# A change to a kernel

A Trainium2 kernel in Tile for eight cores. Each change is traced through the code before it is run; then its result is given, and at the end why.

## The inputs

From the reference program:

~~~python
D_MODEL = 2048
BATCH = 1
SEQ = 512
DEPTH = 1
DIFF_HEADS = 8
DIFF_D = 64
NSA_HEADS = 8
NSA_KV = 2
NSA_GROUP = NSA_HEADS // NSA_KV
NSA_DK = 128
NSA_DV = 128
CMP_LEN = 32
CMP_STRIDE = 16
CMP_HIDDEN = 256
SLC_LEN = 64
SLC_TOPK = 16
WINDOW = 512
N_BUCKETS = 32
MAX_DISTANCE = 128
D_FF = 5632
CONV_W = 3
Q_BLOCK = 128
EPS = 1e-6
NEG = -1e30
FORCE = 1e30
TINY = 1e-30
DIFF_QK = DIFF_HEADS * 2 * DIFF_D
DIFF_V = DIFF_HEADS * 2 * DIFF_D
NSA_Q = NSA_HEADS * NSA_DK
NSA_K = NSA_KV * NSA_DK
NSA_V = NSA_KV * NSA_DV
N_GATES = NSA_HEADS * 3
SPLIT_SIZES = (DIFF_QK, DIFF_QK, DIFF_V, NSA_Q, NSA_K, NSA_V, NSA_K, NSA_V, NSA_K, NSA_V, N_GATES)
IN_COLS = 2 * DIFF_QK + DIFF_V + NSA_Q + 3 * (NSA_K + NSA_V) + N_GATES
MIX_WIDTH = DIFF_HEADS * 2 * DIFF_D + NSA_HEADS * NSA_DV
kernel_name = 'hybrid_diffattn_nsa_convglu_block'
_drawn_inputs = setup_float32
def setup_float32(seed: int = 0) -> dict:
    key = jax.random.key(0)
    ks = jax.random.split(key, 24)
    f32 = jnp.float32
    def nrm(k, shape, scale):
        return jax.random.normal(k, shape, f32) * scale
    def gain(k, shape):
        return 1.0 + 0.05 * jax.random.normal(k, shape, f32)
    return {
        'x': nrm(ks[0], (BATCH, SEQ, D_MODEL), 1.0),
        'pre_mix_norm': gain(ks[1], (DEPTH, D_MODEL)),
        'w_in': nrm(ks[2], (DEPTH, D_MODEL, IN_COLS), D_MODEL ** -0.5),
        'lambda_q1': nrm(ks[3], (DEPTH, DIFF_D), 0.1),
        'lambda_k1': nrm(ks[4], (DEPTH, DIFF_D), 0.1),
        'lambda_q2': nrm(ks[5], (DEPTH, DIFF_D), 0.1),
        'lambda_k2': nrm(ks[6], (DEPTH, DIFF_D), 0.1),
        'diff_subln': gain(ks[7], (DEPTH, 2 * DIFF_D)),
        'cmp_pos_k': nrm(ks[8], (DEPTH, CMP_LEN, NSA_DK), 0.1),
        'cmp_pos_v': nrm(ks[9], (DEPTH, CMP_LEN, NSA_DV), 0.1),
        'cmp_k_w1': nrm(ks[10], (DEPTH, CMP_LEN * NSA_DK, CMP_HIDDEN), (CMP_LEN * NSA_DK) ** -0.5),
        'cmp_k_w2': nrm(ks[11], (DEPTH, CMP_HIDDEN, NSA_DK), CMP_HIDDEN ** -0.5),
        'cmp_v_w1': nrm(ks[12], (DEPTH, CMP_LEN * NSA_DV, CMP_HIDDEN), (CMP_LEN * NSA_DV) ** -0.5),
        'cmp_v_w2': nrm(ks[13], (DEPTH, CMP_HIDDEN, NSA_DV), CMP_HIDDEN ** -0.5),
        'rel_bias': nrm(ks[14], (N_BUCKETS, DIFF_HEADS + NSA_HEADS), 0.5),
        'w_out': nrm(ks[15], (DEPTH, MIX_WIDTH, D_MODEL), MIX_WIDTH ** -0.5),
        'post_mix_norm': gain(ks[16], (DEPTH, D_MODEL)),
        'pre_ffn_norm': gain(ks[17], (DEPTH, D_MODEL)),
        'w_up': nrm(ks[18], (DEPTH, D_MODEL, 2 * D_FF), D_MODEL ** -0.5),
        'conv_w': nrm(ks[19], (DEPTH, CONV_W, 2 * D_FF), CONV_W ** -0.5),
        'conv_b': nrm(ks[20], (DEPTH, 2 * D_FF), 0.01),
        'w_down': nrm(ks[21], (DEPTH, D_FF, D_MODEL), D_FF ** -0.5),
        'post_ffn_norm': gain(ks[22], (DEPTH, D_MODEL)),
    }
def setup_float32(seed=0):
    import zlib
    import numpy as np
    out = dict(_drawn_inputs(seed))
    spreads = {}
    factors = {'lambda_q2': 8.0, 'cmp_pos_k': 8.0, 'conv_b': 6.92}
    for name, (base, spread) in spreads.items():
        noise = np.random.default_rng([zlib.crc32(name.encode()), seed]).standard_normal(out[name].shape)
        drawn = base * np.exp(spread * noise) if base else spread * noise
        out[name] = __import__('jax').numpy.asarray(drawn.astype(out[name].dtype))
    for name, factor in factors.items():
        out[name] = (out[name] * factor).astype(out[name].dtype)
    return out
def setup_inputs():
    return {k: jnp.asarray(v).astype(jnp.bfloat16) for k, v in setup_float32(0).items()}
~~~

## The kernel

This version passes the check below.

~~~python
import math
import numpy as np
import ml_dtypes
import concourse.bass as bass
from concourse import mybir
BF = mybir.dt.bfloat16
F32 = mybir.dt.float32
AF = mybir.ActivationFunctionType
OP = mybir.AluOpType
AX = mybir.AxisListType
GROUPS = [list(range(8))]
ALL = ("core_a", "core_b", "hbm")
D = 2048
EPS = 1e-6
TINY = 1e-30
GC = math.sqrt(2.0 / math.pi)
NEG = -1e30
LAM_INIT = 0.8 - 0.6 * math.exp(-0.0)
def input_shard_spec():
    return {
        "w_down": (None, None, ALL),
        "w_out": (None, None, ALL),
        "post_mix_norm": (None, ALL),
        "pre_ffn_norm": (None, ALL),
        "post_ffn_norm": (None, ALL),
        "cmp_k_w1": (None, "hbm", None),
        "cmp_v_w1": (None, "hbm", None),
    }
def _bucket_table():
    n = np.arange(512)
    nf = np.maximum(n, 1).astype(np.float32)
    large = 16 + (np.log(nf / np.float32(16)) / np.float32(math.log(8.0)) * np.float32(16)).astype(np.int32)
    large = np.minimum(large, 31)
    b = np.where(n < 16, n, large)
    e = np.zeros((33, 640), np.float32)
    for t in range(640):
        delta = 511 - t
        if delta < 0:
            e[32, t] = 1.0
        else:
            e[b[delta], t] = 1.0
    return e
def kernel(tc, ins, outs):
    nc = tc.nc
    bf16 = ml_dtypes.bfloat16
    out = outs[0]
    ident_d = nc.inline_tensor(np.eye(128, dtype=np.float32).astype(bf16), name="ident_c")
    identf_d = nc.inline_tensor(np.eye(128, dtype=np.float32), name="identf_c")
    flip_d = nc.inline_tensor(np.eye(128, dtype=np.float32)[::-1].copy().astype(bf16), name="flip_c")
    onehot_d = nc.inline_tensor(_bucket_table().astype(bf16), name="onehot_c")
    q = np.arange(512)
    c_end = np.arange(31) * 16 + 31
    cm = (c_end[None, :] <= q[:, None]).astype(np.float32).reshape(4, 128, 31).transpose(1, 0, 2)
    cmask_d = nc.inline_tensor(np.ascontiguousarray(cm), name="cmask_c")
    def ag(dst, src, pattern, stream):
        with tc.collective(replica_groups=GROUPS, shared_outs=[dst], sems=1, stream=stream) as cc:
            (recv,) = cc.sems
            inc = cc.remote_dma_broadcast_einops(dst, src, remote_sem=recv, repeat=pattern)
            cc.wait_inc(recv, inc, acquire=[dst])
    from contextlib import ExitStack
    es = ExitStack()
    with es:
        per = es.enter_context(tc.sbuf_pool(name="per", bufs=1))
        psa = es.enter_context(tc.psum_pool(name="psa", bufs=4))
        psb = es.enter_context(tc.psum_pool(name="psb", bufs=4))
        dram = es.enter_context(tc.tile_pool(name="dram", bufs=1, space=bass.MemoryType.DRAM))
        def bank_a(shape, dt=F32):
            return psa.tile(shape, dt, name="a", tag="a")
        def bank_b(shape, dt=F32):
            return psb.tile(shape, dt, name="b", tag="b")
        pid = nc.sync.partition_id()
        r4 = pid % 4
        grp = pid // 4
        x = ins["x"]
        w_in = ins["w_in"]
        ident = per.tile([128, 128], BF, name="ident")
        identf = per.tile([128, 128], F32, name="identf")
        flip = per.tile([128, 128], BF, name="flip")
        onehot = per.tile([33, 640], BF, name="onehot")
        cmask = per.tile([128, 4, 31], F32, name="cmask")
        onesf = per.tile([128, 128], F32, name="onesf")
        mhalf = per.tile([128, 4], F32, name="mhalf")
        wout = per.tile([128, 16, 256], BF, name="wout")
        wu = per.tile([128, 16, 1408], BF, name="wu")
        xres = per.tile([128, 4, 256], BF, name="xres")
        g1b = per.tile([128, 256], BF, name="g1b")
        g2b = per.tile([128, 256], BF, name="g2b")
        g3b = per.tile([128, 256], BF, name="g3b")
        dqT = per.tile([128, 512], BF, name="dqT")
        dkT = per.tile([128, 512], BF, name="dkT")
        nqT = per.tile([128, 512], BF, name="nqT")
        dv = per.tile([128, 4, 128], BF, name="dv")
        gates = per.tile([128, 4, 3], F32, name="gates")
        kvx = per.tile([128, 8, 512], BF, name="kvx")
        cxx = per.tile([128, 8, 64], BF, name="cxx")
        w2 = per.tile([128, 2, 2, 128], BF, name="w2")
        bt = [per.tile([128, 512], F32, name="bt%d" % h) for h in range(2)]
        vs = per.tile([128, 4, 128], BF, name="vs")
        vw = per.tile([128, 4, 128], BF, name="vw")
        kcT = per.tile([128, 31], BF, name="kcT")
        vc = per.tile([31, 128], BF, name="vc")
        pcT = per.tile([32, 4, 128], BF, name="pcT")
        ssx = per.tile([128, 4], F32, name="ssx")
        rs = per.tile([128, 4], F32, name="rs")
        rsh = per.tile([128, 4], F32, name="rsh")
        rsb = per.tile([128, 512], F32, name="rsb")
        gcol = per.tile([128, 18], F32, name="gcol")
        convc = per.tile([128, 4, 12], F32, name="convc")
        neglam = per.tile([128, 1], F32, name="neglam")
        coef = per.tile([128, 4, 4], F32, name="coef")
        posT = per.tile([128, 2, 2, 16], F32, name="posT")
        hid = per.tile([128, 2, 2, 31], BF, name="hid")
        pa_ = ExitStack()
        pb_ = ExitStack()
        p1 = pa_.enter_context(tc.sbuf_pool(name="p1", bufs=1))
        p1b = pb_.enter_context(tc.sbuf_pool(name="p1b", bufs=1, side="right"))
        E = mybir.EngineType
        with tc.manual_schedule(engines={E.PE, E.DVE, E.Activation, E.SP}):
            xr = [p1.tile([128, D], BF, name="xr%d" % t) for t in range(4)]
            wA = p1.tile([128, 16, 512], BF, name="wA")
            scr = p1.tile([128, D], BF, name="scr")
            grow = p1.tile([17, 128], BF, name="grow")
            prow = p1.tile([64, 128], BF, name="prow")
            tabs = p1.tile([33, 2], BF, name="tabs")
            rrow = p1.tile([2, 640], BF, name="rrow")
            hank = [p1.tile([128, 512], BF, name="hank%d" % h) for h in range(2)]
            lamp = p1.tile([128, 2, 64], F32, name="lamp")
            dgf = p1.tile([128, 4, 128], F32, name="dgf")
            xT = p1b.tile([128, 16, 512], BF, name="xT")
            wB = p1b.tile([128, 16, 260], BF, name="wB")
            w1 = p1b.tile([128, 2, 16, 256], BF, name="w1")
            exch = p1b.tile([128, 512], BF, name="exch")
            cxo = p1b.tile([128, 64], BF, name="cxo")
            cmpT = p1b.tile([128, 512], BF, name="cmpT")
            blk = p1b.tile([128, 31, 16], BF, name="blk")
            pos_sel = p1b.tile([128, 16], F32, name="pos_sel")
            crow = p1b.tile([11, 4, 128], BF, name="crow")
            lamv = p1b.tile([128, 4, 64], BF, name="lamv")
            lams = p1b.tile([128, 2], F32, name="lams")
            rdram = dram.tile([2, 640], BF, name="rdram")
            nc.sync.dma_start(out=ident[:], in_=ident_d[:, :])
            nc.sync.dma_start(out=grow[0:16, :], in_=ins["pre_mix_norm"][0, :].rearrange("(k p) -> k p", p=128))
            nc.sync.dma_start(out=grow[16:17, :], in_=ins["diff_subln"][0:1, :])
            for t in range(4):
                nc.sync.dma_start(out=xr[t][:], in_=x[0, t * 128:(t + 1) * 128, :])
            def load_w(dst, c0, n, k0, k1, src0):
                nc.sync.dma_start(
                    out=dst[:, k0:k1, c0:c0 + n],
                    in_=w_in[0, k0 * 128:k1 * 128, bass.ds(src0, n)].rearrange("(k p) c -> p k c", p=128))
            cmp_col = 4096 + (r4 // 2) * 256 + grp * 128
            swa_col = 4608 + r4 * 256 + grp * 128
            for k0 in range(0, 16, 4):
                load_w(wA, 0, 128, k0, k0 + 4, cmp_col)
                load_w(wA, 128, 128, k0, k0 + 4, swa_col)
                load_w(wA, 256, 128, k0, k0 + 4, pid * 128)
                load_w(wA, 384, 128, k0, k0 + 4, 1024 + pid * 128)
            gpid = nc.gpsimd.partition_id()
            nc.vector.memset(tabs[32:33, :], NEG)
            nc.gpsimd.dma_start(out=tabs[0:32, 0:1], in_=ins["rel_bias"][:, bass.ds(gpid, 1)])
            nc.gpsimd.dma_start(out=tabs[0:32, 1:2], in_=ins["rel_bias"][:, bass.ds(gpid + 8, 1)])
            nc.gpsimd.dma_start(out=onehot[:], in_=onehot_d[:, :])
            nc.gpsimd.dma_start(out=identf[:], in_=identf_d[:, :])
            nc.gpsimd.dma_start(out=prow[0:32, :], in_=ins["cmp_pos_k"][0])
            nc.gpsimd.dma_start(out=prow[32:64, :], in_=ins["cmp_pos_v"][0])
            nc.gpsimd.dma_start(out=flip[:], in_=flip_d[:, :])
            for i, nm in enumerate(("lambda_q1", "lambda_k1", "lambda_q2", "lambda_k2")):
                nc.gpsimd.dma_start(out=lamv[:, i, :], in_=ins[nm][0:1, :].broadcast_to([128, 64]))
            for (dst, src) in ((crow[:, 0:3, :], ins["conv_w"][0]), (crow[:, 3:4, :], ins["conv_b"])):
                s3 = src.rearrange("j (a c) -> j a c", a=2)
                for a in range(2):
                    nc.gpsimd.dma_start(out=dst[a * 5:a * 5 + 5], in_=s3[:, a, bass.ds(gpid * 704, 640)].rearrange("j (i p) -> i j p", p=128))
                nc.gpsimd.dma_start(out=dst[10:11].rearrange("i j (a p) -> i j a p", a=2), in_=s3[:, :, bass.ds(gpid * 704 + 640, 64)].rearrange("j a (i p) -> i j a p", p=64))
            nc.vector.memset(onesf[:], 1.0)
            nc.vector.memset(mhalf[:], -0.5)
            nc.vector.memset(cxo[:, 62:64], 0.0)
            def w1_load(h):
                nc.sync.dma_start(out=w1[:, h // 2, (h % 2) * 8:(h % 2) * 8 + 8, :],
                                  in_=ins["cmp_v_w1" if h >= 2 else "cmp_k_w1"][0, (h % 2) * 1024:(h % 2) * 1024 + 1024, :].rearrange("(l p) h -> p l h", p=128))
            tp = bank_b([128, 18], BF)
            nc.tensor.transpose(tp[:, 0:17], grow[:], ident[0:17, 0:17])
            nc.vector.tensor_copy(gcol[:, 0:17], tp[:, 0:17])
            nc.vector.tensor_scalar(out=gcol[:, 17:18], in0=gcol[:, 16:17], scalar1=1.0 - LAM_INIT, scalar2=None, op0=OP.mult)
            for t in range(4):
                for kb in range(4):
                    tp = bank_b([128, 4, 128], BF)
                    for j in range(4):
                        k = kb * 4 + j
                        nc.tensor.transpose(tp[:, j, :], xr[t][:, k * 128:(k + 1) * 128], ident[:])
                    if kb % 2 == 0:
                        nc.vector.tensor_tensor(
                            out=xT[:, kb * 4:kb * 4 + 4, t * 128:(t + 1) * 128], in0=tp[:],
                            in1=gcol[:, kb * 4:kb * 4 + 4].unsqueeze(2).broadcast_to([128, 4, 128]), op=OP.mult)
                    else:
                        for j in range(4):
                            k = kb * 4 + j
                            nc.scalar.activation(xT[:, k, t * 128:(t + 1) * 128], tp[:, j, :], AF.Copy, scale=gcol[:, k:k + 1])
            acc = [bank_a([128, 512]) for _ in range(4)]
            def pass1(k0, k1):
                for k in range(k0, k1):
                    for c in range(4):
                        nc.tensor.matmul(acc[c][:], wA[:, k, c * 128:(c + 1) * 128], xT[:, k, :], start=k == 0, stop=k == 15)
            pass1(0, 4)
            for h0, hn in ((0, 512), (512, 128)):
                tp = bank_b([2, 512])
                nc.tensor.matmul(tp[:, 0:hn], tabs[:], onehot[:, h0:h0 + hn], start=True, stop=True)
                nc.vector.tensor_copy(rrow[:, h0:h0 + hn], tp[:, 0:hn])
            for k0 in range(0, 16, 8):
                load_w(wB, 0, 128, k0, k0 + 8, 3072 + pid * 128)
            w1_load(0)
            nc.sync.dma_start(out=rdram[:], in_=rrow[:])
            w1_load(1)
            for h in range(2):
                src = rdram[h:h + 1, :]
                hk = bass.AP(src.tensor, src.offset, [[1, 128], [1, 512]])
                nc.sync.dma_start(out=hank[h][:], in_=hk)
            w1_load(2)
            w1_load(3)
            for k0 in range(0, 16, 8):
                load_w(wB, 128, 128, k0, k0 + 8, 2048 + pid * 128)
                load_w(wB, 256, 3, k0, k0 + 8, 5632 + pid * 3)
            nc.sync.dma_start(out=cmask[:], in_=cmask_d[:, :, :])
            nc.sync.dma_start(out=w2[:, 0, :, :], in_=ins["cmp_k_w2"][0].rearrange("(h p) c -> p h c", p=128))
            nc.sync.dma_start(out=w2[:, 1, :, :], in_=ins["cmp_v_w2"][0].rearrange("(h p) c -> p h c", p=128))
            for k0 in range(0, 16, 2):
                nc.sync.dma_start(out=wout[:, k0:k0 + 2, :], in_=ins["w_out"][0, k0 * 128:(k0 + 2) * 128, :].rearrange("(k p) c -> p k c", p=128))
            nc.sync.dma_start(out=xres[:], in_=x[0, :, bass.ds(pid * 256, 256)].rearrange("(t p) c -> p t c", p=128))
            nc.sync.dma_start(out=g1b[:], in_=ins["post_mix_norm"][0:1, :].broadcast_to([128, 256]))
            nc.sync.dma_start(out=g2b[:], in_=ins["pre_ffn_norm"][0:1, :].broadcast_to([128, 256]))
            nc.sync.dma_start(out=g3b[:], in_=ins["post_ffn_norm"][0:1, :].broadcast_to([128, 256]))
            wup = ins["w_up"][0].rearrange("k (a c) -> k a c", a=2)
            for k in range(16):
                rows = slice(k * 128, (k + 1) * 128)
                for a in range(2):
                    nc.sync.dma_start(out=wu[:, k, a * 704:a * 704 + 448], in_=wup[rows, a, bass.ds(pid * 704, 448)])
                nc.sync.dma_start(out=wu[:, k, :].rearrange("p (a c) -> p a c", a=2)[:, :, 448:704],
                                  in_=wup[rows, :, bass.ds(pid * 704 + 448, 256)])
            for t in range(4):
                nc.scalar.activation(scr[:], xr[t][:], AF.Square, accum_out=ssx[:, t:t + 1])
            pass1(4, 12)
            tp = bank_b([128, 64], BF)
            nc.tensor.transpose(tp[:], prow[:], ident[0:64, 0:64])
            nc.vector.tensor_copy(posT[:], tp[:].rearrange("p (a b l) -> p a b l", a=2, b=2))
            vpid = nc.vector.partition_id()
            nc.vector.tensor_copy(pos_sel[:], posT[:].rearrange("p a b l -> p (a b) l")[:, bass.ds(vpid % 4, 1), :].rearrange("p a l -> p (a l)"))
            nc.vector.tensor_scalar(out=rs[:], in0=ssx[:], scalar1=1.0 / D, scalar2=EPS, op0=OP.mult, op1=OP.add)
            nc.gpsimd.tensor_tensor(out=rs[:], in0=rs[:], in1=mhalf[:], op=OP.pow)
            nc.vector.tensor_scalar(out=rsh[:], in0=rs[:], scalar1=0.5, scalar2=None, op0=OP.mult)
            for t in range(4):
                nc.vector.tensor_scalar(out=dgf[:, t, :], in0=identf[:], scalar1=rs[:, t:t + 1], scalar2=None, op0=OP.mult)
            pass1(12, 15)
            rp = bank_b([128, 512])
            for t in range(4):
                nc.tensor.matmul(rp[:, t * 128:(t + 1) * 128], onesf[:], dgf[:, t, :], start=True, stop=True)
            nc.vector.tensor_copy(rsb[:], rp[:])
            pass1(15, 16)
            tpid = nc.tensor.partition_id()
            kvsel = (tpid // 2) % 2
            tgrp = tpid // 4
            nc.vector.tensor_tensor(out=exch[:], in0=acc[1][:], in1=rsb[:], op=OP.mult)
            ag(kvx[:], exch[:], "R p f -> S p R f", "kv")
            nc.vector.scalar_tensor_tensor(out=dqT[:], in0=acc[2][:], scalar=0.125, in1=rsb[:], op0=OP.mult, op1=OP.mult)
            nc.vector.tensor_tensor(out=dkT[:], in0=acc[3][:], in1=rsb[:], op=OP.mult)
            nc.vector.tensor_tensor(out=cmpT[:], in0=acc[0][:], in1=rsb[:], op=OP.mult)
            c3 = cmpT[:].rearrange("p (c l) -> p c l", l=16)
            nc.vector.tensor_tensor(
                out=blk[:], in0=c3[:, bass.ds(vpid % 2, 31), :],
                in1=pos_sel[:].unsqueeze(1).broadcast_to([128, 31, 16]), op=OP.add)
            nqp = bank_a([128, 512])
            for k in range(16):
                nc.tensor.matmul(nqp[:], wB[:, k, 0:128], xT[:, k, :], start=k == 0, stop=k == 15)
            for h in range(2):
                tp = bank_b([128, 512])
                nc.tensor.matmul(tp[:], flip[:], hank[h][:], start=True, stop=True)
                nc.scalar.copy(bt[h][:], tp[:])
            nc.vector.scalar_tensor_tensor(out=nqT[:], in0=nqp[:], scalar=128.0 ** -0.5, in1=rsb[:], op0=OP.mult, op1=OP.mult)
            nc.vector.tensor_tensor(out=lamp[:], in0=lamv[:, 0:4:2, :], in1=lamv[:, 1:4:2, :], op=OP.mult)
            nc.vector.tensor_reduce(out=lams[:], in_=lamp[:], axis=AX.X, op=OP.add)
            tp = bank_b([128, 4, 12], BF)
            for j in range(4):
                nc.tensor.transpose(tp[:, j, 0:11], crow[:, j, :], ident[0:11, 0:11])
            nc.vector.tensor_copy(convc[:, :, 0:11], tp[:, :, 0:11])
        pa_.close()
        at = es.enter_context(tc.sbuf_pool(name="at", bufs=2, reuse_waits="tile"))
        hpre = at.tile([128, 2, 62], F32, name="hpre", bufs=1)
        hsq = at.tile([128, 2, 62], F32, name="hsq", bufs=1)
        lc = at.tile([128, 4, 31], F32, name="lc", bufs=1)
        cneg = at.tile([128, 4, 31], F32, name="cneg", bufs=1)
        pc = at.tile([128, 4, 32], BF, name="pc", bufs=1)
        cst = at.tile([128, 3, 4], F32, name="cst", bufs=1)
        nc.gpsimd.tensor_scalar(out=cneg[:], in0=cmask[:], scalar1=1.0, scalar2=-NEG, op0=OP.subtract, op1=OP.mult)
        nc.scalar.activation(lams[:], lams[:], AF.Exp)
        nc.vector.tensor_scalar(out=lams[:, 0:1], in0=lams[:, 0:1], scalar1=LAM_INIT, scalar2=None, op0=OP.add)
        nc.vector.tensor_tensor(out=neglam[:], in0=lams[:, 1:2], in1=lams[:, 0:1], op=OP.subtract)
        nc.vector.memset(coef[:, :, 0:1], 1.0)
        nc.vector.tensor_copy(coef[:, :, 1:2], neglam[:].unsqueeze(1).broadcast_to([128, 4, 1]))
        def compress():
            hp = bank_b([128, 2, 32])
            for h in range(2):
                for l in range(16):
                    nc.tensor.matmul(hp[:, h, 0:31], w1[:, bass.ds(kvsel, 1), l, h * 128:(h + 1) * 128].rearrange("p a m -> p (a m)"),
                                     blk[:, :, l], start=l == 0, stop=l == 15)
            nc.vector.tensor_copy(cxo[:, 0:62].rearrange("p (h c) -> p h c", h=2), hp[:, :, 0:31])
            ag(cxx[:], cxo[:], "R p f -> S p R f", "cx")
        def dv_mm(t):
            dvp = bank_b([128, 132])
            for k in range(16):
                nc.tensor.matmul(dvp[:, 0:131], xT[:, k, t * 128:(t + 1) * 128], wB[:, k, 128:259], start=k == 0, stop=k == 15)
            nc.scalar.activation(dv[:, t, :], dvp[:, 0:128], AF.Copy, scale=rs[:, t:t + 1])
            nc.scalar.activation(gates[:, t, :], dvp[:, 128:131], AF.Tanh, scale=rsh[:, t:t + 1])
        def kv(i, c0, n):
            return kvx[:].rearrange("p (g i) f -> p g i f", g=2)[:, bass.ds(tgrp, 1), i, c0:c0 + n].rearrange("p g f -> p (g f)")
        ggrp = gpid // 4
        def gate_fin(t0, t1):
            nc.vector.tensor_scalar(out=gates[:, t0:t1, :], in0=gates[:, t0:t1, :], scalar1=0.5, scalar2=0.5, op0=OP.mult, op1=OP.add)
            nc.vector.tensor_copy(coef[:, t0:t1, 2:4], gates[:, t0:t1, 1:3])
        def kv_prep():
            for (src, dst) in ((1, vs), (3, vw)):
                tp = bank_b([128, 4, 128], BF)
                for t in range(4):
                    nc.tensor.transpose(tp[:, t, :], kv(src, t * 128, 128), ident[:])
                nc.scalar.copy(dst[:], tp[:])
        def cmp_kv():
            c4 = cxx[:].rearrange("p (g a b) f -> p g a b f", g=2, a=2)
            nc.gpsimd.tensor_tensor(out=hpre[:], in0=c4[:, bass.ds(ggrp, 1), :, 0, 0:62].rearrange("p g a f -> p (g a) f"), in1=c4[:, bass.ds(ggrp, 1), :, 1, 0:62].rearrange("p g a f -> p (g a) f"), op=OP.add)
            nc.gpsimd.tensor_tensor(out=hsq[:], in0=hpre[:], in1=hpre[:], op=OP.mult)
            nc.gpsimd.tensor_scalar(out=hsq[:], in0=hsq[:], scalar1=GC * 0.044715, scalar2=GC, op0=OP.mult, op1=OP.add)
            nc.gpsimd.tensor_tensor(out=hsq[:], in0=hsq[:], in1=hpre[:], op=OP.mult)
            nc.scalar.activation(hsq[:], hsq[:], AF.Tanh)
            nc.gpsimd.tensor_scalar(out=hsq[:], in0=hsq[:], scalar1=0.5, scalar2=0.5, op0=OP.mult, op1=OP.add)
            nc.gpsimd.tensor_tensor(out=hid[:].rearrange("p a h c -> p a (h c)"), in0=hsq[:], in1=hpre[:], op=OP.mult)
            cp = bank_b([128, 32])
            for h in range(2):
                nc.tensor.matmul(cp[:, 0:31], w2[:, 0, h, :], hid[:, 0, h, :], start=h == 0, stop=h == 1)
            nc.vector.tensor_copy(kcT[:], cp[:, 0:31])
            cp = bank_b([31, 128])
            for h in range(2):
                nc.tensor.matmul(cp[:], hid[:, 1, h, :], w2[:, 1, h, :], start=h == 0, stop=h == 1)
            nc.vector.tensor_copy(vc[:], cp[:])
        def cmp_att():
            lp = bank_b([128, 4, 32])
            for t in range(4):
                nc.tensor.matmul(lp[:, t, 0:31], nqT[:, t * 128:(t + 1) * 128], kcT[:], start=True, stop=True)
            nc.vector.tensor_tensor(out=lc[:], in0=lp[:, :, 0:31], in1=cneg[:], op=OP.add)
            nc.vector.tensor_reduce(out=cst[:, 0, :], in_=lc[:], axis=AX.X, op=OP.max)
            nc.vector.tensor_tensor(out=lc[:], in0=lc[:], in1=cst[:, 0, :].unsqueeze(2).broadcast_to([128, 4, 31]), op=OP.subtract)
            nc.scalar.activation(lc[:], lc[:], AF.Exp)
            nc.vector.tensor_tensor(out=lc[:], in0=lc[:], in1=cmask[:], op=OP.mult)
            nc.vector.tensor_reduce(out=cst[:, 1, :], in_=lc[:], axis=AX.X, op=OP.add)
            nc.vector.tensor_scalar(out=cst[:, 1, :], in0=cst[:, 1, :], scalar1=TINY, scalar2=None, op0=OP.max)
            nc.vector.reciprocal(out=cst[:, 1, :], in_=cst[:, 1, :])
            nc.vector.tensor_tensor(out=cst[:, 2, :], in0=cst[:, 1, :], in1=gates[:, :, 0], op=OP.mult)
            nc.vector.tensor_tensor(out=pc[:, :, 0:31], in0=lc[:], in1=cst[:, 2, :].unsqueeze(2).broadcast_to([128, 4, 31]), op=OP.mult)
        def cmp_tr():
            tp = bank_b([32, 4, 128], BF)
            for t in range(4):
                nc.tensor.transpose(tp[0:31, t, :], pc[:, t, 0:31], ident[:])
            nc.vector.tensor_copy(pcT[0:31], tp[0:31])
        att = [dict() for _ in range(4)]
        def scores(t, h):
            nk = (t + 1) * 128
            qs = slice(t * 128, (t + 1) * 128)
            A = att[t]
            lsum = at.tile([128, 2], F32, name="lsum%d" % h)
            nmx = at.tile([128, 2], F32, name="nmx%d" % h)
            cc = at.tile([128, 2], F32, name="cc%d" % h)
            A["ps%d" % h] = ps = [at.tile([128, 512], BF, name="p%d" % m, bufs=2) for m in (2 * h, 2 * h + 1)]
            A["dg%d" % h] = dg = [at.tile([128, 128], BF, name="dg%d" % m, bufs=2) for m in (2 * h, 2 * h + 1)]
            sps = []
            for i in range(2):
                sp = bank_a([128, 512])
                sps.append(sp)
                if h == 0:
                    rows = slice(i * 64, i * 64 + 64)
                    nc.tensor.matmul(sp[:, 0:nk], dqT[rows, qs], dkT[rows, 0:nk], start=True, stop=True)
                else:
                    nc.tensor.matmul(sp[:, 0:nk], nqT[:, qs], kv(2 * i, 0, nk), start=True, stop=True)
            for i in range(2):
                sn = sps[i]
                A["ttr%d" % h] = nc.vector.tensor_tensor_reduce(out=sn[:, 0:nk], in0=sps[i][:, 0:nk], in1=bt[h][:, 384 - t * 128:512],
                                               scale=-1.0, scalar=3.0e38, op0=OP.add, op1=OP.min, accum_out=nmx[:, i:i + 1])
                nc.scalar.activation(ps[i][:, 0:nk], sn[:, 0:nk], AF.Exp, bias=nmx[:, i:i + 1], scale=-1.0,
                                     accum_out=lsum[:, i:i + 1])
            A["fin%d" % h] = (lsum, cc)
        def weights(t, h):
            A = att[t]
            lsum, cc = A["fin%d" % h]
            dg = A["dg%d" % h]
            nc.vector.tensor_scalar(out=cc[:], in0=lsum[:], scalar1=TINY, scalar2=None, op0=OP.max)
            nc.vector.reciprocal(out=cc[:], in_=cc[:])
            nc.vector.tensor_tensor(out=cc[:], in0=cc[:], in1=coef[:, t, 2 * h:2 * h + 2], op=OP.mult)
            for i in range(2):
                if i == 0:
                    nc.scalar.activation(dg[i][:], ident[:], AF.Copy, scale=cc[:, i:i + 1])
                else:
                    nc.vector.tensor_scalar(out=dg[i][:], in0=ident[:], scalar1=cc[:, i:i + 1], scalar2=None, op0=OP.mult)
        def ptrans(t, srcs, eng):
            pp = bank_b([128, 4, 128])
            for kb in range(t + 1):
                for i, (p, d) in enumerate(srcs):
                    nc.tensor.matmul(pp[:, kb, :], p[:, kb * 128:(kb + 1) * 128], d[:], start=i == 0, stop=i == len(srcs) - 1)
            pt = at.tile([128, 4, 128], BF, name="pt", bufs=4)
            if eng == "act":
                nc.scalar.copy(pt[:, 0:t + 1, :], pp[:, 0:t + 1, :])
            else:
                nc.vector.tensor_copy(pt[:, 0:t + 1, :], pp[:, 0:t + 1, :])
            return pt
        def diff_tr(t):
            A = att[t]
            A["ptd"] = ptrans(t, list(zip(A["ps0"], A["dg0"])), "act")
        def diff_pv(t):
            A = att[t]
            od = bank_b([128, 128])
            for kb in range(t + 1):
                nc.tensor.matmul(od[:], A["ptd"][:, kb, :], dv[:, kb, :], start=kb == 0, stop=kb == t)
            A["ods"] = ods = at.tile([128, 128], BF, name="ods")
            osq = at.tile([128, 128], BF, name="osq", bufs=1)
            sso = at.tile([128, 2], F32, name="sso")
            nc.scalar.activation(osq[:], od[:], AF.Square, accum_out=sso[:, 0:1])
            nc.vector.tensor_copy(ods[:], od[:])
            nc.vector.tensor_scalar(out=sso[:, 1:2], in0=sso[:, 0:1], scalar1=1.0 / 128, scalar2=EPS, op0=OP.mult, op1=OP.add)
            nc.gpsimd.tensor_tensor(out=sso[:, 1:2], in0=sso[:, 1:2], in1=mhalf[:, 0:1], op=OP.pow)
            A["sso"] = sso
        def diff_out(t):
            A = att[t]
            A["mix"] = at.tile([128, 2, 128], BF, name="mix", bufs=4)
            dgo = at.tile([128, 128], BF, name="dgo")
            nc.vector.tensor_scalar(out=dgo[:], in0=ident[:], scalar1=A["sso"][:, 1:2], scalar2=None, op0=OP.mult)
            odt = bank_b([128, 128])
            nc.tensor.matmul(odt[:], A["ods"][:], dgo[:], start=True, stop=True)
            nc.scalar.activation(A["mix"][:, 0, :], odt[:], AF.Copy, scale=gcol[:, 17:18])
        def nsa_tr(t):
            A = att[t]
            A["pts"] = ptrans(t, [(A["ps1"][0], A["dg1"][0])], "act")
            A["ptw"] = ptrans(t, [(A["ps1"][1], A["dg1"][1])], "dve")
        def nsa_pv(t):
            A = att[t]
            on = bank_b([128, 128])
            nc.tensor.matmul(on[:], vc[:], pcT[0:31, t, :], start=True, stop=False)
            for kb in range(t + 1):
                nc.tensor.matmul(on[:], vs[:, kb, :], A["pts"][:, kb, :], start=False, stop=False)
            for kb in range(t + 1):
                nc.tensor.matmul(on[:], vw[:, kb, :], A["ptw"][:, kb, :], start=False, stop=kb == t)
            nc.scalar.copy(A["mix"][:, 1, :], on[:])
            ag(mixA[t][:], A["mix"][:], "R p j f -> S p R j f", "mix%d" % (t % 2))
        def rstd(dst, src):
            nc.vector.tensor_scalar(out=dst, in0=src, scalar1=1.0 / D, scalar2=EPS, op0=OP.mult, op1=OP.add)
            nc.gpsimd.tensor_tensor(out=dst, in0=dst, in1=mhalf[:, 0:1], op=OP.pow)
        def out_mm(t):
            A = att[t]
            y = bank_b([128, 256])
            n = 0
            for j in range(2):
                for R in range(8):
                    nc.tensor.matmul(y[:], mixA[t][:, R, j, :], wout[:, j * 8 + R, :], start=n == 0, stop=n == 15)
                    n += 1
            st = at.tile([128, 4], F32, name="st")
            A["yg"] = yg = at.tile([128, 256], F32, name="yg")
            sc = at.tile([128, 256], BF, name="sc")
            sc2 = at.tile([128, 256], BF, name="sc2", tag="sc")
            nc.gpsimd.memset(st[:, 3:4], 0.0)
            nc.scalar.activation(sc[:], y[:], AF.Square, accum_out=st[:, 0:1])
            nc.vector.tensor_tensor(out=yg[:], in0=y[:], in1=g1b[:], op=OP.mult)
            nc.vector.tensor_tensor_reduce(out=sc2[:], in0=xres[:, t, :], in1=yg[:], scale=2.0, scalar=0.0,
                                           op0=OP.mult, op1=OP.add, accum_out=st[:, 1:2])
            nc.scalar.activation(sc[:], yg[:], AF.Square, accum_out=st[:, 2:3])
            ag(stA[t][:], st[:], "R p f -> S p R f", "st%d" % (t % 2))
        def out_norm(t):
            yg = att[t]["yg"]
            tot = at.tile([128, 4], F32, name="tot")
            r12 = at.tile([128, 2], F32, name="r12")
            nc.vector.tensor_reduce(out=tot[:], in_=stA[t][:].rearrange("p r f -> p f r"), axis=AX.X, op=OP.add)
            rstd(r12[:, 0:1], tot[:, 0:1])
            nc.vector.scalar_tensor_tensor(out=tot[:, 3:4], in0=tot[:, 2:3], scalar=r12[:, 0:1], in1=tot[:, 1:2], op0=OP.mult, op1=OP.add)
            nc.vector.scalar_tensor_tensor(out=tot[:, 3:4], in0=tot[:, 3:4], scalar=r12[:, 0:1], in1=ssx[:, t:t + 1], op0=OP.mult, op1=OP.add)
            rstd(r12[:, 1:2], tot[:, 3:4])
            nc.vector.scalar_tensor_tensor(out=x2[:, t, :], in0=yg[:], scalar=r12[:, 0:1], in1=xres[:, t, :], op0=OP.mult, op1=OP.add)
            att[t]["h2"] = h2 = at.tile([128, 256], BF, name="h2")
            nc.vector.scalar_tensor_tensor(out=h2[:], in0=x2[:, t, :], scalar=r12[:, 1:2], in1=g2b[:], op0=OP.mult, op1=OP.mult)
        def out_send(t):
            h2 = att[t]["h2"]
            tp = bank_b([128, 2, 128], BF)
            for j in range(2):
                nc.tensor.transpose(tp[:, j, :], h2[:, j * 128:(j + 1) * 128], ident[:])
            h2l = at.tile([128, 2, 128], BF, name="h2l")
            nc.vector.tensor_copy(h2l[:], tp[:])
            ag(h2T[:, :, 2 + t * 128:2 + (t + 1) * 128], h2l[:], "R p j f -> S p (R j) f", "h%d" % (t % 2))
        actA = [None] * 4
        def up_proj(t):
            rhs = slice(t * 128, t * 128 + 130)
            act = at.tile([128, 6, 128], BF, name="act", bufs=2)
            gat = at.tile([128, 512], BF, name="gat", tag="p0")
            upt = at.tile([128, 512], BF, name="upt", tag="p1")
            rst = at.tile([128, 512], BF, name="rst", tag="p2")
            def conv(idx, dst):
                u = bank_a([128, 130])
                for k in range(16):
                    if idx < 10:
                        c0 = idx * 128 if idx < 5 else 704 + (idx - 5) * 128
                        nc.tensor.matmul(u[:], wu[:, k, c0:c0 + 128], h2T[:, k, rhs], start=k == 0, stop=k == 15)
                    else:
                        nc.tensor.matmul(u[0:64, :], wu[:, k, 640:704], h2T[:, k, rhs], start=k == 0, stop=k == 15)
                        nc.tensor.matmul(u[64:128, :], wu[:, k, 1344:1408], h2T[:, k, rhs], start=k == 0, stop=k == 15)
                cv = at.tile([128, 128], F32, name="cv", bufs=4)
                nc.scalar.activation(cv[:], u[:, 2:130], AF.Identity, bias=convc[:, 3, idx:idx + 1], scale=convc[:, 2, idx:idx + 1])
                nc.vector.scalar_tensor_tensor(out=cv[:], in0=u[:, 1:129], scalar=convc[:, 1, idx:idx + 1], in1=cv[:], op0=OP.mult, op1=OP.add)
                nc.vector.scalar_tensor_tensor(out=dst, in0=u[:, 0:128], scalar=convc[:, 0, idx:idx + 1], in1=cv[:], op0=OP.mult, op1=OP.add)
            for i in range(4):
                conv(i, gat[:, i * 128:(i + 1) * 128])
                yield
                conv(5 + i, upt[:, i * 128:(i + 1) * 128])
                yield
            nc.scalar.activation(gat[:], gat[:], AF.Gelu_apprx_tanh)
            nc.vector.tensor_tensor(out=act[:, 0:4, :].rearrange("p i f -> p (i f)"), in0=gat[:], in1=upt[:], op=OP.mult)
            conv(4, rst[:, 0:128])
            nc.scalar.activation(rst[:, 0:128], rst[:, 0:128], AF.Gelu_apprx_tanh)
            yield
            conv(9, rst[:, 128:256])
            nc.vector.tensor_tensor(out=act[:, 4, :], in0=rst[:, 0:128], in1=rst[:, 128:256], op=OP.mult)
            yield
            conv(10, rst[:, 256:384])
            nc.scalar.activation(rst[64:128, 384:512], rst[0:64, 256:384], AF.Gelu_apprx_tanh)
            nc.vector.tensor_tensor(out=act[64:128, 5, :], in0=rst[64:128, 384:512], in1=rst[64:128, 256:384], op=OP.mult)
            nc.gpsimd.memset(act[0:64, 5, :], 0.0)
            actA[t] = p2.tile([128, 8, 6, 128], BF, name="actA", tag="actA", bufs=2)
            ag(actA[t][:], act[:], "R p i f -> S p R i f", "act%d" % (t % 2))
        def down_proj(t):
            y = bank_b([128, 256])
            n = 0
            for R in range(8):
                for i in range(5):
                    nc.tensor.matmul(y[:], actA[t][:, R, i, :], wd[:, R, i, :], start=n == 0, stop=False)
                    n += 1
            for R in range(8):
                nc.tensor.matmul(y[:], actA[t][64:128, R, 5, :], wdr[64:128, R, :], start=False, stop=R == 7)
            st = at.tile([128, 4], F32, name="st3")
            yg = at.tile([128, 256], F32, name="yg3", tag="yg")
            sc = at.tile([128, 256], BF, name="sc")
            nc.gpsimd.memset(st[:, 1:4], 0.0)
            nc.scalar.activation(sc[:], y[:], AF.Square, accum_out=st[:, 0:1])
            nc.vector.tensor_tensor(out=yg[:], in0=y[:], in1=g3b[:], op=OP.mult)
            stB = p2.tile([128, 8, 4], F32, name="stB", tag="stB", bufs=2)
            ag(stB[:], st[:], "R p f -> S p R f", "st%d" % (t % 2))
            tot = at.tile([128, 2], F32, name="tot3")
            nc.vector.tensor_reduce(out=tot[:, 0:1], in_=stB[:, :, 0], axis=AX.X, op=OP.add)
            rstd(tot[:, 1:2], tot[:, 0:1])
            fo = at.tile([128, 256], BF, name="fo")
            nc.vector.scalar_tensor_tensor(out=fo[:], in0=yg[:], scalar=tot[:, 1:2], in1=x2[:, t, :], op0=OP.mult, op1=OP.add)
            fin = p2.tile([128, 8, 256], BF, name="fin", tag="fin", bufs=2)
            ag(fin[:], fo[:], "R p f -> S p R f", "fin%d" % (t % 2))
            nc.sync.dma_start(out=out[0, t * 128:(t + 1) * 128, :], in_=fin[:].rearrange("p r f -> p (r f)"))
        def run(g):
            for _ in g:
                pass
        with tc.manual_schedule(engines={E.PE}):
            scores(0, 0)
            compress()
            dv_mm(0)
            gate_fin(0, 1)
            kv_prep()
            scores(0, 1)
            weights(0, 0)
            diff_tr(0)
            scores(1, 0)
            dv_mm(1)
            weights(0, 1)
            diff_pv(0)
            nsa_tr(0)
            dv_mm(2)
            weights(1, 0)
            diff_tr(1)
            diff_out(0)
            dv_mm(3)
            gate_fin(1, 4)
            pb_.close()
            p2 = es.enter_context(tc.sbuf_pool(name="p2", bufs=1, side="right", reuse_waits="tile"))
            wd = p2.tile([128, 8, 5, 256], BF, name="wd")
            wdr = p2.tile([128, 8, 256], BF, name="wdr")
            h2T = p2.tile([128, 16, 514], BF, name="h2T")
            x2 = p2.tile([128, 4, 256], F32, name="x2")
            wdn = ins["w_down"][0]
            for R in range(8):
                for i0, i1 in ((0, 2), (2, 4), (4, 5)):
                    nc.sync.dma_start(out=wd[:, R, i0:i1, :], in_=wdn[R * 704 + i0 * 128:R * 704 + i1 * 128, :].rearrange("(i p) c -> p i c", p=128))
            for R0 in range(0, 8, 4):
                nc.sync.dma_start(out=wdr[64:128, R0:R0 + 4, :], in_=wdn.rearrange("(r q) c -> q r c", q=704)[640:704, R0:R0 + 4])
            mixA = [p2.tile([128, 8, 2, 128], BF, name="mixA%d" % t) for t in range(4)]
            stA = [p2.tile([128, 8, 4], F32, name="stA%d" % t) for t in range(4)]
            nc.gpsimd.memset(h2T[:, :, 0:2], 0.0)
            cmp_kv()
            cmp_att()
            scores(1, 1)
            diff_pv(1)
            scores(2, 0)
            weights(1, 1)
            nsa_tr(1)
            cmp_tr()
            nsa_pv(0)
            diff_out(1)
            weights(2, 0)
            diff_tr(2)
            nsa_pv(1)
            scores(2, 1)
            diff_pv(2)
            scores(3, 0)
            weights(2, 1)
            nsa_tr(2)
            diff_out(2)
            out_mm(0)
            nsa_pv(2)
            scores(3, 1)
            weights(3, 0)
            diff_tr(3)
            out_mm(1)
            diff_pv(3)
            with tc.issue_after(att[3]["ttr1"].ins):
                out_norm(0)
            weights(3, 1)
            nsa_tr(3)
            out_send(0)
            diff_out(3)
            nsa_pv(3)
            out_mm(2)
            out_norm(1)
            out_send(1)
            u0 = up_proj(0)
            next(u0)
            next(u0)
            out_mm(3)
            next(u0)
            out_norm(2)
            next(u0)
            next(u0)
            out_send(2)
            next(u0)
            next(u0)
            out_norm(3)
            next(u0)
            out_send(3)
            run(u0)
            run(up_proj(1))
            down_proj(0)
            run(up_proj(2))
            down_proj(1)
            run(up_proj(3))
            down_proj(2)
            down_proj(3)
~~~

## The check

Each version is built for the chip and then run in the instruction-level simulator with its race detector on. The run must end, and the outputs must be finite and agree with the reference within bounds. A version can fail by a data race, a semaphore race, a deadlock, NaN or inf, wrong values, a read of memory that it has not written, or a refusal by the build. The simulator fills memory that was never written with NaN and refuses most reads of bytes that still belong to an earlier tile. Tile gives a tile its slot at its first write; tiles of one tag take their slots in the order in which the code first writes them, while other ready work may be reordered; a deadlock over slots is found when the kernel is built. The race detector takes semaphore waits and drains, with what follows from them, as order. Queue order serves between TensorE's matmuls and transposes, except in the row-tile case below; on another engine it does not order a compute instruction's write after an earlier compute instruction's read, whatever the distance. It also counts as data races, when nothing orders them, two engines on one PSUM bank and 32-partition quadrant, reads included; two matmuls from different row tiles of one tiling mode into one bank and quadrant; and two Pool instructions in which different Q7 cores both read or both write the same 16 partitions, the cores being counted from each operand's start partition. A wait on an engine's compute instruction covers its earlier compute instructions. Most reads of SBUF or PSUM bytes last written under another tensor's name are refused, padding included.

## Change 1, to the kernel above

~~~diff
--- before.py
+++ after.py
@@ -256,18 +256,27 @@
             tpid = nc.tensor.partition_id()
             kvsel = (tpid // 2) % 2
             tgrp = tpid // 4
-            nc.vector.tensor_tensor(out=exch[:], in0=acc[1][:], in1=rsb[:], op=OP.mult)
-            ag(kvx[:], exch[:], "R p f -> S p R f", "kv")
-            nc.vector.scalar_tensor_tensor(out=dqT[:], in0=acc[2][:], scalar=0.125, in1=rsb[:], op0=OP.mult, op1=OP.mult)
-            nc.vector.tensor_tensor(out=dkT[:], in0=acc[3][:], in1=rsb[:], op=OP.mult)
             nc.vector.tensor_tensor(out=cmpT[:], in0=acc[0][:], in1=rsb[:], op=OP.mult)
             c3 = cmpT[:].rearrange("p (c l) -> p c l", l=16)
             nc.vector.tensor_tensor(
                 out=blk[:], in0=c3[:, bass.ds(vpid % 2, 31), :],
                 in1=pos_sel[:].unsqueeze(1).broadcast_to([128, 31, 16]), op=OP.add)
+            nc.vector.tensor_tensor(out=exch[:], in0=acc[1][:], in1=rsb[:], op=OP.mult)
+            ag(kvx[:], exch[:], "R p f -> S p R f", "kv")
+            nc.vector.scalar_tensor_tensor(out=dqT[:], in0=acc[2][:], scalar=0.125, in1=rsb[:], op0=OP.mult, op1=OP.mult)
+            nc.vector.tensor_tensor(out=dkT[:], in0=acc[3][:], in1=rsb[:], op=OP.mult)
             nqp = bank_a([128, 512])
-            for k in range(16):
-                nc.tensor.matmul(nqp[:], wB[:, k, 0:128], xT[:, k, :], start=k == 0, stop=k == 15)
+            for k in range(8):
+                nc.tensor.matmul(nqp[:], wB[:, k, 0:128], xT[:, k, :], start=k == 0, stop=False)
+            hp = bank_b([128, 2, 32])
+            for h in range(2):
+                for l in range(16):
+                    nc.tensor.matmul(hp[:, h, 0:31], w1[:, bass.ds(kvsel, 1), l, h * 128:(h + 1) * 128].rearrange("p a m -> p (a m)"),
+                                     blk[:, :, l], start=l == 0, stop=l == 15)
+            nc.vector.tensor_copy(cxo[:, 0:62].rearrange("p (h c) -> p h c", h=2), hp[:, :, 0:31])
+            ag(cxx[:], cxo[:], "R p f -> S p R f", "cx")
+            for k in range(8, 16):
+                nc.tensor.matmul(nqp[:], wB[:, k, 0:128], xT[:, k, :], start=False, stop=k == 15)
             for h in range(2):
                 tp = bank_b([128, 512])
                 nc.tensor.matmul(tp[:], flip[:], hank[h][:], start=True, stop=True)
@@ -293,14 +302,6 @@
         nc.vector.tensor_tensor(out=neglam[:], in0=lams[:, 1:2], in1=lams[:, 0:1], op=OP.subtract)
         nc.vector.memset(coef[:, :, 0:1], 1.0)
         nc.vector.tensor_copy(coef[:, :, 1:2], neglam[:].unsqueeze(1).broadcast_to([128, 4, 1]))
-        def compress():
-            hp = bank_b([128, 2, 32])
-            for h in range(2):
-                for l in range(16):
-                    nc.tensor.matmul(hp[:, h, 0:31], w1[:, bass.ds(kvsel, 1), l, h * 128:(h + 1) * 128].rearrange("p a m -> p (a m)"),
-                                     blk[:, :, l], start=l == 0, stop=l == 15)
-            nc.vector.tensor_copy(cxo[:, 0:62].rearrange("p (h c) -> p h c", h=2), hp[:, :, 0:31])
-            ag(cxx[:], cxo[:], "R p f -> S p R f", "cx")
         def dv_mm(t):
             dvp = bank_b([128, 132])
             for k in range(16):
@@ -309,7 +310,7 @@
             nc.scalar.activation(gates[:, t, :], dvp[:, 128:131], AF.Tanh, scale=rsh[:, t:t + 1])
         def kv(i, c0, n):
             return kvx[:].rearrange("p (g i) f -> p g i f", g=2)[:, bass.ds(tgrp, 1), i, c0:c0 + n].rearrange("p g f -> p (g f)")
-        ggrp = gpid // 4
+        vgrp = vpid // 4
         def gate_fin(t0, t1):
             nc.vector.tensor_scalar(out=gates[:, t0:t1, :], in0=gates[:, t0:t1, :], scalar1=0.5, scalar2=0.5, op0=OP.mult, op1=OP.add)
             nc.vector.tensor_copy(coef[:, t0:t1, 2:4], gates[:, t0:t1, 1:3])
@@ -321,13 +322,13 @@
                 nc.scalar.copy(dst[:], tp[:])
         def cmp_kv():
             c4 = cxx[:].rearrange("p (g a b) f -> p g a b f", g=2, a=2)
-            nc.gpsimd.tensor_tensor(out=hpre[:], in0=c4[:, bass.ds(ggrp, 1), :, 0, 0:62].rearrange("p g a f -> p (g a) f"), in1=c4[:, bass.ds(ggrp, 1), :, 1, 0:62].rearrange("p g a f -> p (g a) f"), op=OP.add)
-            nc.gpsimd.tensor_tensor(out=hsq[:], in0=hpre[:], in1=hpre[:], op=OP.mult)
-            nc.gpsimd.tensor_scalar(out=hsq[:], in0=hsq[:], scalar1=GC * 0.044715, scalar2=GC, op0=OP.mult, op1=OP.add)
-            nc.gpsimd.tensor_tensor(out=hsq[:], in0=hsq[:], in1=hpre[:], op=OP.mult)
+            nc.vector.tensor_tensor(out=hpre[:], in0=c4[:, bass.ds(vgrp, 1), :, 0, 0:62].rearrange("p g a f -> p (g a) f"), in1=c4[:, bass.ds(vgrp, 1), :, 1, 0:62].rearrange("p g a f -> p (g a) f"), op=OP.add)
+            nc.vector.tensor_tensor(out=hsq[:], in0=hpre[:], in1=hpre[:], op=OP.mult)
+            nc.vector.tensor_scalar(out=hsq[:], in0=hsq[:], scalar1=GC * 0.044715, scalar2=GC, op0=OP.mult, op1=OP.add)
+            nc.vector.tensor_tensor(out=hsq[:], in0=hsq[:], in1=hpre[:], op=OP.mult)
             nc.scalar.activation(hsq[:], hsq[:], AF.Tanh)
-            nc.gpsimd.tensor_scalar(out=hsq[:], in0=hsq[:], scalar1=0.5, scalar2=0.5, op0=OP.mult, op1=OP.add)
-            nc.gpsimd.tensor_tensor(out=hid[:].rearrange("p a h c -> p a (h c)"), in0=hsq[:], in1=hpre[:], op=OP.mult)
+            nc.vector.tensor_scalar(out=hsq[:], in0=hsq[:], scalar1=0.5, scalar2=0.5, op0=OP.mult, op1=OP.add)
+            nc.vector.tensor_tensor(out=hid[:].rearrange("p a h c -> p a (h c)"), in0=hsq[:], in1=hpre[:], op=OP.mult)
             cp = bank_b([128, 32])
             for h in range(2):
                 nc.tensor.matmul(cp[:, 0:31], w2[:, 0, h, :], hid[:, 0, h, :], start=h == 0, stop=h == 1)
@@ -404,6 +405,10 @@
             else:
                 nc.vector.tensor_copy(pt[:, 0:t + 1, :], pp[:, 0:t + 1, :])
             return pt
+        def get_mix(t):
+            if "mix" not in att[t]:
+                att[t]["mix"] = at.tile([128, 2, 128], BF, name="mix", bufs=4)
+            return att[t]["mix"]
         def diff_tr(t):
             A = att[t]
             A["ptd"] = ptrans(t, list(zip(A["ps0"], A["dg0"])), "act")
@@ -422,12 +427,12 @@
             A["sso"] = sso
         def diff_out(t):
             A = att[t]
-            A["mix"] = at.tile([128, 2, 128], BF, name="mix", bufs=4)
             dgo = at.tile([128, 128], BF, name="dgo")
             nc.vector.tensor_scalar(out=dgo[:], in0=ident[:], scalar1=A["sso"][:, 1:2], scalar2=None, op0=OP.mult)
             odt = bank_b([128, 128])
             nc.tensor.matmul(odt[:], A["ods"][:], dgo[:], start=True, stop=True)
-            nc.scalar.activation(A["mix"][:, 0, :], odt[:], AF.Copy, scale=gcol[:, 17:18])
+            mix = get_mix(t)
+            nc.scalar.activation(mix[:, 0, :], odt[:], AF.Copy, scale=gcol[:, 17:18])
         def nsa_tr(t):
             A = att[t]
             A["pts"] = ptrans(t, [(A["ps1"][0], A["dg1"][0])], "act")
@@ -440,8 +445,10 @@
                 nc.tensor.matmul(on[:], vs[:, kb, :], A["pts"][:, kb, :], start=False, stop=False)
             for kb in range(t + 1):
                 nc.tensor.matmul(on[:], vw[:, kb, :], A["ptw"][:, kb, :], start=False, stop=kb == t)
-            nc.scalar.copy(A["mix"][:, 1, :], on[:])
-            ag(mixA[t][:], A["mix"][:], "R p j f -> S p R j f", "mix%d" % (t % 2))
+            mix = get_mix(t)
+            nc.scalar.copy(mix[:, 1, :], on[:])
+        def mix_send(t):
+            ag(mixA[t][:], att[t]["mix"][:], "R p j f -> S p R j f", "mix%d" % (t % 2))
         def rstd(dst, src):
             nc.vector.tensor_scalar(out=dst, in0=src, scalar1=1.0 / D, scalar2=EPS, op0=OP.mult, op1=OP.add)
             nc.gpsimd.tensor_tensor(out=dst, in0=dst, in1=mhalf[:, 0:1], op=OP.pow)
@@ -553,19 +560,21 @@
                 pass
         with tc.manual_schedule(engines={E.PE}):
             scores(0, 0)
-            compress()
             dv_mm(0)
             gate_fin(0, 1)
             kv_prep()
             scores(0, 1)
             weights(0, 0)
-            diff_tr(0)
             scores(1, 0)
             dv_mm(1)
+            diff_tr(0)
+            cmp_kv()
             weights(0, 1)
+            nsa_tr(0)
             diff_pv(0)
-            nsa_tr(0)
+            cmp_att()
             dv_mm(2)
+            scores(1, 1)
             weights(1, 0)
             diff_tr(1)
             diff_out(0)
@@ -586,39 +595,42 @@
             mixA = [p2.tile([128, 8, 2, 128], BF, name="mixA%d" % t) for t in range(4)]
             stA = [p2.tile([128, 8, 4], F32, name="stA%d" % t) for t in range(4)]
             nc.gpsimd.memset(h2T[:, :, 0:2], 0.0)
-            cmp_kv()
-            cmp_att()
-            scores(1, 1)
-            diff_pv(1)
-            scores(2, 0)
             weights(1, 1)
             nsa_tr(1)
             cmp_tr()
             nsa_pv(0)
+            mix_send(0)
+            diff_pv(1)
+            scores(2, 0)
+            nsa_pv(1)
             diff_out(1)
+            mix_send(1)
+            scores(2, 1)
             weights(2, 0)
             diff_tr(2)
-            nsa_pv(1)
-            scores(2, 1)
+            with tc.high_priority():
+                out_mm(0)
+            weights(2, 1)
+            nsa_tr(2)
             diff_pv(2)
             scores(3, 0)
-            weights(2, 1)
-            nsa_tr(2)
+            nsa_pv(2)
             diff_out(2)
-            out_mm(0)
-            nsa_pv(2)
+            mix_send(2)
             scores(3, 1)
+            with tc.high_priority():
+                out_mm(1)
             weights(3, 0)
             diff_tr(3)
-            out_mm(1)
-            diff_pv(3)
             with tc.issue_after(att[3]["ttr1"].ins):
                 out_norm(0)
+            out_send(0)
             weights(3, 1)
+            diff_pv(3)
             nsa_tr(3)
-            out_send(0)
             diff_out(3)
             nsa_pv(3)
+            mix_send(3)
             out_mm(2)
             out_norm(1)
             out_send(1)
~~~

### Trace

1. The diff, hunk by hunk.
 a. Projection block: the `cmpT`/`blk` DVE work moves ahead of `exch`, `kvx`, `dqT`, `dkT`. `nqp` (tag "a") splits into k 0..7 and 8..15, with the compression matmuls into `hp` (tag "b"), the `cxo` copy and the "cx" broadcast between them.
 b. `compress()` is deleted from the later block.
 c. `ggrp = gpid // 4` becomes `vgrp = vpid // 4`, and the elementwise steps of `cmp_kv` go from GpSimd to VectorE (`cxx`, `hpre`, `hsq`, `hid`).
 d. `get_mix` is added. `diff_out` and `nsa_pv` take `mix` (bufs 4) from it, and the broadcast moves into `mix_send`.
 e. First half of the PE schedule: `diff_tr(0)` goes after `dv_mm(1)`, `cmp_kv()` and `cmp_att()` move up, `nsa_tr(0)` goes before `diff_pv(0)`, and `scores(1, 1)` moves up. These touch tags a, b, pt, p0..p3, dg0..dg3 and the buffers `gates`, `kcT`, `vc`, `pc`.
 f. Second half: calls are reordered, `mix_send` calls added, and `out_mm(0)` and `out_mm(1)` placed under `high_priority`.

2. Hunk a, data. `blk` needs `cmpT`, `vpid` and `pos_sel`; `pos_sel` is written after the `posT` copy, before `pass1(12, 15)`. `cmpT` needs `acc[0]` and `rsb`, both complete after `pass1(15, 16)`. `w1` comes from `w1_load(0)` to `w1_load(3)`, issued earlier, and `kvsel` is set two lines above. `c3[:, bass.ds(vpid % 2, 31), :]` spans blocks 0..30 or 1..31 of 32, inside the tile. Every new read has an earlier writer of the same name.

3. Hunk a, PSUM. Does splitting `nqp` around `hp` disturb its accumulation? The PSUM page of the Trainium skill says that a first matmul clears written-bits over its own 2 KiB bank and quadrants. `nqp` is a tag "a" tile and `hp` a tag "b" tile, so their banks differ. `start` is true only at k=0, the second loop passes `start=False`, and `stop` falls at k=15. Inside `hp`, h=0 completes 16 matmuls before h=1 starts; h=1's clear removes bits but not h=0's data, which accumulates no further. Closed.

4. Hunk a, slots. `nqp` needs a fifth tag "a" tile after `acc[0..3]`. It takes the first released one, and the DVE readers of all four precede any DVE work that depends on `nqp`. `hp` needs one of four "b" banks; the earlier "b" tiles all have readers ahead in DVE order. On DVE, the `cxo` copy waits only for PE's `hp` group, which waits on `blk`, earlier on DVE. No cycle.

5. Hunk a, `cxo[:, 62:64]` is zeroed by the early memset, so the whole [128, 64] source of the broadcast is written. `cxx` is filled on each core by all eight senders, and every core sends before any PE wait on `cxx`. Closed.

6. Hunks b and c. No printed call to `compress` remains. VectorE may read and write SBUF, and all operands start at partition 0, so there is no quadrant mismatch between inputs. `c4[:, bass.ds(vgrp, 1), :, 0, 0:62]` selects g = 0 or 1 of 2, and the index is now a VectorE value. No remaining use of `ggrp` is printed.

7. Hunk d. For t=0, `diff_out(0)` precedes `nsa_pv(0)`, so the first write is `mix[:, 0, :]`. For t=1, `nsa_pv(1)` precedes `diff_out(1)`, and `get_mix` creates the tile there. `mix_send(t)` follows both halves at t=0, 1, 2 and 3, so both halves are written before each broadcast. Four slots serve four tiles.

8. Hunk e, tag "pt" (bufs 4). First writes run ptd0, pts0, ptw0, ptd1, pts1, ptw1. `diff_pv(0)` releases ptd0 before ptd1. By `nsa_tr(1)` the live tiles are pts0, ptw0, ptd1 and pts1, which is four; ptw1 is a fifth. Does that lock up? Its copy is a DVE instruction, and DVE is not in this block's `manual_schedule(engines={E.PE})`. PE has already written `pp` in a "b" bank and goes on to `cmp_tr` and `nsa_pv(0)`, needing two more banks. `nsa_pv(0)` reads `pcT`, pts0 and ptw0, none of which needs ptw1. It then frees pts0 for ptw1, provided that the `pcT` copy on DVE is taken ahead of the waiting one, which reordering of ready work permits. No forced cycle.

9. Hunk e, tags p and dg (bufs 2). `scores(2, 0)` needs p0 and p1 of t=0, read by `diff_tr(0)`, earlier. `scores(2, 1)` needs p2 and p3 of t=0, read by `nsa_tr(0)`, earlier. `scores(3, 1)` needs those of t=1, read by `nsa_tr(1)`, earlier. Closed.

10. Hunk e, `cmp_kv()` after `diff_tr(0)`. It needs `cxx` (step 5), `w2` and the at-pool tiles, and writes `kcT` and `vc`. `cmp_att()` then needs `nqT`, `kcT`, `cneg` and `cmask`, all earlier.

11. Hunk e, the other operand of `cmp_att()`:
 `nc.vector.tensor_tensor(out=cst[:, 2, :], in0=cst[:, 1, :], in1=gates[:, :, 0], op=OP.mult)`.
 It reads `gates[:, t, 0]` for t=0..3 at once. Who has written them? `dv_mm(t)` writes `gates[:, t, :]` through the Tanh, and `gate_fin` maps that by 0.5·g + 0.5. The new call order is `dv_mm(0)`, `gate_fin(0, 1)`, `dv_mm(1)`, `diff_tr(0)`, `cmp_kv()`, `weights(0, 1)`, `nsa_tr(0)`, `diff_pv(0)`, `cmp_att()`, `dv_mm(2)`, …, `dv_mm(3)`, `gate_fin(1, 4)`.
 - t=0: written and finished.
 - t=1: a raw tanh, not yet scaled.
 - t=2 and t=3: no writer has been issued.
 Before the change `cmp_att()` stood after `gate_fin(1, 4)`, so all four columns were final.

12. Could another line have filled `gates[:, 2:4, 0]`? `gates` is a `per` tile with bufs 1. The lines naming it are the Tanh in `dv_mm`, the two in `gate_fin`, and the multiply in `cmp_att`. There is no memset. Could scheduling rescue it? The read is traced before the writes, so the writes of t=2 and t=3 are ordered behind it as writes after a read. On every schedule the multiply therefore sees bytes that were never written. `per` is the first pool and stays open, so those bytes belong to no earlier tile and hold the simulator's NaN fill.

13. Consequence. If that read went through, `cst[:, 2, 2:4]` would become NaN, then `pc` for t=2 and 3, then `pcT` and `on`. At t=1 the gate would in addition be tanh instead of sigmoid.

14. Hunk f, briefly. `weights(1, 1)` reads `coef[:, 1, 2:4]` after `gate_fin(1, 4)`, so it is correct. `out_mm(0)` reads `mixA[0]` after `mix_send(0)`. `att[3]["ttr1"]` exists, since `scores(3, 1)` precedes `issue_after`. `out_send(0)` follows `out_norm(0)`. Nothing further.

15. Weighing. The slot pressure on "pt" in step 8 resolves through DVE reordering, at most a possible trouble. The early `cmp_att()` of step 11 is certain on every schedule: it multiplies by `gates[:, 2:4, 0]` before any instruction has written those bytes. The first event is that read of never-written memory; a NaN in `cst` and the wrong gate at t=1 would follow from the same misplacement. The forecast is a failure by a read of unwritten memory, with NaN as the nearest other name for it.

Verdict before the run: it reads memory that it has not written, or goes out of bounds (chance of passing: 3 in 100).

### Result

The version read memory that it had not written, or went out of bounds.

~~~text
concourse.bass_interp.WorkerFailure: Worker process crashed during simulation: 1 (exit code 1), 2 (exit code 1), 3 (exit code 1), 4 (exit code 1), 5 (exit code 1), 6 (exit code 1), 7 (exit code 1), 8 (exit code 1)
Worker 1 raised RuntimeError: Attempt to read data for sbuf tensor gates_124 (id: 23) accessed memory that's partially uninitialized
(The other workers' errors are in this exception's `raised`, and on stderr.)
~~~

## Trying a fix

Steps 11 and 12 found this fault: the message's `gates_124` is the `gates` tile that `cmp_att()` reads at all four t, before `dv_mm(2)` and `dv_mm(3)`. A repair must put the call behind `gate_fin(1, 4)`, which also covers t=1; `cmp_kv()` can stay early.

~~~diff
--- before.py
+++ after.py
@@ -573,5 +573,4 @@
             nsa_tr(0)
             diff_pv(0)
-            cmp_att()
             dv_mm(2)
             scores(1, 1)
@@ -581,4 +580,5 @@
             dv_mm(3)
             gate_fin(1, 4)
+            cmp_att()
             pb_.close()
             p2 = es.enter_context(tc.sbuf_pool(name="p2", bufs=1, side="right", reuse_waits="tile"))
~~~

All four `gates` columns are then written and mapped before the multiply, and `pc` is still traced before `cmp_tr()`. The call takes one more "b" bank after `dv_mm(3)`, freed by its own add. The "pt" order is that of the passing kernel. What remains is a race in the reordered second half, hidden so far by the early crash, or a slot cycle; the failing version did build, so a slot cycle is less likely. Chance of passing: 85 in 100.

The patched version passed the check.

The run confirms that `cmp_att()` behind `gate_fin(1, 4)` cures the fault; the patched version was not run on a chip. The patch gives up the early place of `cmp_att()`; moving only the multiply by `gates` and the `pc` product would have kept its rest early, so "A repair must put the call behind `gate_fin(1, 4)`" is too strong: only those two instructions have to stand there. "The "pt" order is that of the passing kernel" holds for first writes, not releases: there `diff_pv(1)` precedes `nsa_tr(1)`.

## Why change 1 failed

The rule that decides is the check's: a VectorE read of SBUF bytes that nothing has written is refused. Tile takes its dependencies from the traced order, so a later write waits for an earlier read and cannot supply it. Before the change, the place of `cmp_att()` behind the last `gate_fin` protected the multiply.

A chip would be harmed too (not run): the code's order alone makes `pc` use stale SBUF bytes for tiles 2 and 3 and an unscaled gate for tile 1.

The trace in hindsight. Step 11 decided it, and step 12 ruled out a rescue by scheduling; both hold. Step 4 is false in one clause: not all earlier "b" tiles are read on DVE, since the `xT` transposes of odd `kb` are read by `nc.scalar.activation`. Its conclusion stands, because the last four "b" tiles before `hp` (two for `rrow`, one for `posT`, and `rp`) are read on DVE. The slot question of step 8 on tag "pt", which rested on reordering of ready DVE work, is settled for the build and simulator: the patched version keeps the same order of the "pt" writes and releases and `bufs=4`, and it passed. The raw-tanh gate of tile 1, named in steps 11 and 13, is gone by the same move.

To carry over. When a call is moved earlier in a schedule, list every slice it reads of a buffer filled tile by tile, and check that the writers of all those slices, including a finishing step such as `gate_fin`, are still issued before it.
